# A change to a kernel

A Trainium2 kernel in raw Bass. Each change is traced through the code before it is run; then its result is given, and at the end why.

## The inputs

From the reference program:

~~~python
D_MODEL = 1024
BATCH = 1
SEQ = 512
DEPTH = 2
N_EVEN = (DEPTH + 1) // 2
N_ODD = DEPTH // 2
A_HEADS = 8
HEAD_DIM = 64
A_WIDTH = A_HEADS * HEAD_DIM
ATTN_BLOCK = 128
B_WIDTH = D_MODEL // 2
B_BLOCKS = 8
B_BLOCK_DIM = B_WIDTH // B_BLOCKS
CONV_WIDTH = 4
RG_C = 8.0
IN_AB = 3 * A_WIDTH + A_HEADS + 2 * B_WIDTH
C_WIDTH = 2 * D_MODEL
C_GROUPS = 8
C_GROUP_DIM = C_WIDTH // C_GROUPS
C_CHUNK = 128
MEM_LEN = 256
X_HEADS = 4
X_HEAD_DIM = D_MODEL // X_HEADS
N_GROUPS = 4
EXPERTS_PER_GROUP = 8
N_EXPERTS = N_GROUPS * EXPERTS_PER_GROUP
TOP_K = 2
D_EXPERT = D_MODEL // 2
EPS = 1e-6
kernel_name = "hybrid_fox_rglru_gmlp_hmoe"
~~~

The reference program's inputs, by name, type and shape:

~~~text
x: float32 [1, 512, 1024]
mem: float32 [1, 256, 1024]
norm_mix: float32 [2, 1024]
norm_cross: float32 [2, 1024]
norm_mem: float32 [2, 1024]
norm_ffn: float32 [2, 1024]
ab_w_in: float32 [1, 1024, 2568]
ab_f_bias: float32 [1, 8]
ab_q_gain: float32 [1, 64]
ab_k_gain: float32 [1, 64]
ab_conv_w: float32 [1, 4, 512]
ab_conv_b: float32 [1, 512]
ab_wa: float32 [1, 8, 64, 64]
ab_ba: float32 [1, 512]
ab_wx: float32 [1, 8, 64, 64]
ab_bx: float32 [1, 512]
ab_lambda: float32 [1, 512]
ab_w_out: float32 [1, 1024, 1024]
c_w_in: float32 [1, 1024, 4096]
c_b_in: float32 [1, 4096]
c_v_gain: float32 [1, 2048]
c_w_s: float32 [1, 8, 128, 128]
c_b_s: float32 [1, 8, 128]
c_w_out: float32 [1, 2048, 1024]
x_wq: float32 [2, 1024, 1024]
x_wkv: float32 [2, 1024, 2048]
x_wo: float32 [2, 1024, 1024]
x_q_gain: float32 [2, 256]
x_k_gain: float32 [2, 256]
moe_wg: float32 [2, 1024, 4]
moe_bg: float32 [2, 4]
moe_we: float32 [2, 1024, 32]
moe_be: float32 [2, 32]
moe_w_gate: float32 [2, 32, 1024, 512]
moe_w_up: float32 [2, 32, 1024, 512]
moe_w_down: float32 [2, 32, 512, 1024]
~~~

## The kernel

This version passes the check below. Parts that the changes do not touch are left out, as marked.

~~~python
from contextlib import ExitStack
import concourse.bass as bass
from concourse import mybir
F32 = mybir.dt.float32
F32R = mybir.dt.float32r
U32 = mybir.dt.uint32
I32 = mybir.dt.int32
ACT = mybir.ActivationFunctionType
ALU = mybir.AluOpType
AX = mybir.AxisListType
P = 128
D = 1024
KD = D // P
T = 512
TM = T // P
MEM = 256
MM = MEM // P
# ... lines 18 to 23 left out
X_HEADS, X_DIM = 4, 256
# ... lines 25 to 59 left out
def dense_plan():
    plan, unit = {}, 0
    for layer in range(LAYERS):
        dense = ([("in", 10), ("out", 4)] if layer % 2 == 0 else [("cin", 16), ("cout", 8)])
        for name, units in dense + [("kv", 6), ("xq", 4), ("kv3", 2), ("xo", 4)]:
# ... lines 65 to 98 left out
def first_step(name, layer, c):
    return STEP0["kv3", layer] if (name, c) == ("kv", 3) else STEP0[name, layer] + steps_of(name) * c
def round_plan():
    names, half = [], {}
    for l in range(LAYERS):
        names += [("nmix", l, m) for m in range(TM)]
        if l % 2 == 0:
# ... lines 106 to 112 left out
            names += [("out", l, 1)] + [("nmem", l, m) for m in range(MM)]
            half.update({("out", l, 1): 0, ("nmem", l, 0): 1, ("nmem", l, 1): 1})
        else:
            names += [("cin", l, 0), ("rrow", l, 0)] + [("cin", l, c) for c in range(1, 8)]
            names += [("mix", l, 0), ("cout", l, 0), ("cout", l, 1)] + [("nmem", l, m) for m in range(MM)]
# ... lines 118 to 120 left out
        names += [("kv", l, 0), ("ncross", l, 0), ("kv", l, 1), ("ncross", l, 1), ("kv", l, 2), ("ncross", l, 2), ("ncross", l, 3)]
        names += [("xq", l, 0), ("xkT", l, 0), ("xkT", l, 1), ("xq", l, 1)]
        names += [("kv", l, 3)]
        half.update({("nmix", l, m): l for m in range(TM)})
        half.update({("ncross", l, m): 0 if m == 1 else 1 for m in range(TM)})
        half.update({("kv", l, 0): 1, ("kv", l, 1): 0, ("kv", l, 2): 1, ("xkT", l, 0): 1, ("xkT", l, 1): 1})
        names += [("xo", l, c) for c in range(2)]
        half.update({("xq", l, 0): 0, ("xq", l, 1): 1, ("kv", l, 3): 0, ("xo", l, 0): 0, ("xo", l, 1): 1})
# ... lines 129 to 137 left out
    return {name: i for i, name in enumerate(names)}, half, nth
# ... lines 139 to 141 left out
DENSE = ("in", "out", "cin", "cout", "kv", "xq", "xo")
# ... lines 143 to 148 left out
GAIN_OF = {"in": "mix", "cin": "mix", "kv": "mem", "kv3": "mem", "xq": "cross"}
PACK = {}
PACKED = 0
for _name, _parts, _shape in (("fbias", A_HEADS, (1,)), ("qg", A_DIM, (1,)), ("kg", A_DIM, (1,)),
                              ("convw", P, (4, CONV)), ("convb", P, (4,)), ("bab", P, (4,)), ("bxb", P, (4,)),
                              ("lam", P, (4,)), ("xqg", P, (LAYERS, 2)), ("xkg", P, (LAYERS, 2)),
# ... lines 155 to 161 left out
def program(nc, A, out):
    ctx = ExitStack()
    with ctx:
# ... lines 165 to 171 left out
        def sb(name, shape, dt=F32, over=None, skip=0):
            if over is None:
                off = at[0]
                at[0] += -(-width(shape) // 32) * 32
            else:
                off = spot[over][0] + skip
                assert skip + width(shape) <= spot[over][1], (name, over)
            spot[name] = (off, width(shape))
            return nc.alloc_sbuf_tensor_at(name, shape, dt, offset=off)
        def sem(name):
            return ctx.enter_context(nc.semaphore(name))
        x = sb("x", [P, TM, D])
        ring = sb("ring", [P, RING, UNIT])
        split_buf = sb("split_buf", [P, 2 * STAGE * 512])
        wh = sb("wh", [P, STAGE, 512], F32R, over="split_buf")
        wl = sb("wl", [P, STAGE, 512], F32R, over="split_buf", skip=STAGE * 2048)
        slot6 = sb("slot6", [P, UNIT], over="split_buf")
# ... lines 189 to 197 stand in the diff
        ones = sb("ones", [P, P], F32R)
        causal = sb("causal", [P, P], F32R)
        identr = sb("identr", [P, P], F32R)
        ckey = sb("ckey", [P, TM * A_HEADS])
        iota = sb("iota", [P, SLOTS])
        ids = sb("ids", [P, EXPERTS])
        fold = sb("fold", [2 * ROUTES, ROUTES])
        halfp = sb("halfp", [P, 32])
        columns_of = sb("columns_of", [P, 8])
        onecol, slot_no = columns_of[:, 0:1], columns_of[:, 1:3]
        wcol = columns_of[:, 4:6]
# ... lines 209 to 222 left out
        extra = sb("extra", [P, 16384])
        small = sb("small", [P, PACKED])
        assert at[0] <= nc.sbuf_usable_end, (at[0], nc.sbuf_usable_end)
        junk = sb("junk", [P, D], over="work")
        prob = sb("prob", [P, 4, MEM], over="work")
# ... lines 228 to 237 left out
        xqg, xkg, gcol, ub, vg, rbias = sm("xqg"), sm("xkg"), sm("gcol"), sm("ub"), sm("vg"), sm("rbias")
# ... lines 239 to 248 left out
        E = 1024
# ... lines 250 to 259 left out
        pt2 = sb("pt2", [P, PT_COLS], over="nat")
        pt3 = sb("pt3", [P, PT_COLS], over="extra", skip=56 * E)
        negcr = sb("negcr", [P, T], F32R, over="nat", skip=5 * E)
# ... lines 263 to 265 left out
        qn = sb("qn", [P, TM, A_W], over="nat")
        xcT = sb("xcT", [P, 4, T], over="gain")
        iT = sb("iT", [P, 4, T], over="extra", skip=16 * E)
        aT = sb("aT", [P, 4, T], over="gain")
# ... lines 270 to 275 left out
        v1 = sb("v1", [P, TM, C_W], over="extra", skip=0)
        uT = sb("uT", [P, 16, T], over="extra", skip=32 * E)
        gh = sb("gh", [P, 16, T], F32R, over="acts")
        gl = sb("gl", [P, 16, T], F32R, over="extra", skip=32 * E)
        vbias = sb("vbias", [P, 2048], over="nat")
        wsT = sb("wsT", [P, C_GROUPS, P], over="wblk")
        wsn = sb("wsn", [P, C_GROUPS, P], over="extra", skip=28 * 1024)
        bs = sb("bs", [P, C_GROUPS, P], over="work", skip=4096)
        gt = sb("gt", [P, 2, T], over="work")
        vjunk = sb("vjunk", [P, T], over="extra", skip=36 * E)
        mem = sb("mem", [P, MM, D], over="nat")
        mem_junk = sb("mem_junk", [P, D], over="wblk")
# ... lines 288 to 296 stand in the diff
        gmax = sb("gmax", [P, TM], over="extra", skip=21 * E)
        gbest = sb("gbest", [P, TM, 4], over="extra", skip=21 * E + 128)
        gcode = sb("gcode", [P, TM, 4], over="extra", skip=21 * E + 256)
        gtop = sb("gtop", [P, TM], over="extra", skip=21 * E + 384)
        ge = sb("ge", [P, TM, 4], over="extra", skip=21 * E + 448)
        gee = sb("gee", [P, TM, 4], over="extra", skip=21 * E + 512)
        gw = sb("gw", [P, TM, 1], over="extra", skip=21 * E + 576)
        goff = sb("goff", [P, TM, 4], over="extra", skip=21 * E + 640)
        em8 = sb("em8", [P, TM, 8], over="extra", skip=21 * E + 832)
        ei8 = sb("ei8", [P, TM, 8], U32, over="extra", skip=22 * E)
        w01 = sb("w01", [P, TM, 2], over="extra", skip=22 * E + 128)
        ed = sb("ed", [P, TM, 1], over="extra", skip=22 * E + 192)
# ... lines 309 to 321 left out
        yh = sb("yh", [P, D], F32R, over="acts", skip=0)
        yl = sb("yl", [P, D], F32R, over="acts", skip=4 * E)
# ... lines 324 to 334 left out
        tabw = sb("tabw", [P, EXPERTS, TM, 4], F32R, over="nat")
# ... lines 336 to 341 left out
        xnl = sb("xnl", [P, TM, D], F32R, over="extra", skip=32 * E)
        xnh = sb("xnh", [P, TM, D], F32R, over="extra", skip=48 * E)
        ps = ctx.enter_context(nc.psum_tensor("ps", [P, 8, 512], F32))
# ... lines 345 to 349 left out
        consts_ready = sem("consts_ready")
        params = sem("params_loaded")
        x_loaded = [sem(f"x_loaded{m}") for m in range(TM)]
        squares = sem("squares")
        norm_rstd = sem("norm_rstd")
        var_ready, rstd_ready = sem("var_ready"), sem("rstd_ready")
        hi_ready = sem("hi_ready")
        sq_ready, sq_used = sem("sq_ready"), sem("sq_used")
        heads_ready = sem("heads_ready")
        res_added = sem("res_added")
        out_stored = sem("out_stored")
        S = {n: sem(n) for n in (
# ... lines 362 to 368 stand in the diff
            "h_ready hT_done hT_ready yh_ready y_split mixed y_added half_down half_mixed half_out"
        ).split()}
        over_full = [sem(f"over_full{l}") for l in range(LAYERS)]
        over_step = [sem(f"over_step{l}") for l in range(LAYERS)]
        chain, achain, pchain = sem("dve_chain"), sem("act_chain"), sem("pool_chain")
        settled = sem("settled")
        block = ctx.enter_context(nc.Block())
        x_in = A["x"].rearrange("b (m p) d -> p (b m) d", p=P)
        x_out = out.rearrange("b (m p) d -> p (b m) d", p=P)
        mem_in = A["mem"].rearrange("b (m p) d -> p (b m) d", p=P)
        IN_COL = [0, A_W, 3 * A_W + A_HEADS, 2 * A_W, 3 * A_W + A_HEADS + B_W]
        def kcols(w, c0, n):
            return w[:, c0:c0 + n].rearrange("(k p) n -> p k n", p=P)
        def dense_unit(name, l, u):
            if name == "cout":
                c, part = divmod(u, 4)
                return kcols(A["c_w_out"][0], 512 * c, 512)[:, 4 * part:4 * part + 4], 512
            c = u // 2
            w, col = {"in": (A["ab_w_in"][0], IN_COL[c % 5]),
                      "out": (A["ab_w_out"][0], 512 * c),
                      "cin": (A["c_w_in"][0], 512 * ((c + 4) % 8)),
                      "kv": (A["x_wkv"][l], 512 * c),
# ... lines 391 to 397 left out
        def expert_unit(l, q, j):
            stage, p = divmod(j, 2)
# ... lines 400 to 423 left out
        def thin_view(part):
            return thin_w[:, 0:KD * 2 * ROUTES].rearrange("p (k n) -> p k n", n=2 * ROUTES)[:, :, part * ROUTES:(part + 1) * ROUTES]
        def by_row(v):
            return v.rearrange("p (c k) -> p k c", k=KD)
        def half_by_row(v, c):
            return by_row(v)[:, :, 64 * c:64 * (c + 1)]
        def half_row(v, c):
            return v.rearrange("p (k c) -> p k c", k=KD)[:, :, 64 * c:64 * (c + 1)]
        def after(eng, s, n):
            if not isinstance(n, int) or n > 0:
                eng.wait_ge(s, n)
# ... lines 435 to 440 stand in the diff
            return 4 * HALF[name] + (TURN_BANK[name[:2]][name[2]] if name[:2] in TURN_BANK else 0)
        def round_done(eng, name):
            if name[0] in DENSE:
                eng.wait_ge(w_used, first_step(*name) + steps_of(name[0]))
            else:
                eng.wait_ge(acc_done, PLAIN[name] + 1)
            return first_bank(name)
        def took(name):
            return taken[HALF[name]]
        def wait_taken(eng, name):
            eng.wait_ge(taken[HALF[name]], NTH[name] + 1)
# ... lines 452 to 457 left out
        def gain_of_step(t):
            for (name, l), t0 in STEP0.items():
                if t0 <= t < t0 + STEPS * PLAN[name, l][1]:
                    if name not in GAIN_OF:
                        return None
                    at_ = (KINDS.index(GAIN_OF[name]) * LAYERS + l) * KD + (t - t0) % KD
# ... lines 464 to 477 left out
        def split_lo(dve, pos, upto):
            for t in range(pos, upto):
# ... lines 480 to 482 left out
                if g is None:
                    dve.tensor_tensor(wl[:, t % STAGE, :], ring[:, SLOT[unit], 512 * s:512 * (s + 1)],
                                      wh[:, t % STAGE, :].bitcast(F32), ALU.subtract).then_inc(wl_ready, 1)
                else:
                    dve.scalar_tensor_tensor(out=wl[:, t % STAGE, :], in0=ring[:, SLOT[unit], 512 * s:512 * (s + 1)], scalar=g,
                                             in1=wh[:, t % STAGE, :].bitcast(F32), op0=ALU.mult, op1=ALU.subtract)\
                       .then_inc(wl_ready, 1)
            return max(pos, upto)
        def unit_of_step(t):
            for key, t0 in STEP0.items():
                if t0 <= t < t0 + STEPS * PLAN[key][1]:
                    return PLAN[key][0] + (t - t0) // STEPS, (t - t0) % STEPS
            raise AssertionError(t)
        N_STEPS = _steps
        items_x = [(h, i) for h in range(X_HEADS) for i in range(TM)]
        N_ITEMS = len(items_x)
        SCORES, SCORE_BANK, PT_BANK, Q_BANK, O_BANK = 3, (2, 0, 1), (4, 7), (2, 3, 2, 3, 3, 3, 3, 3), 5
# ... lines 500 to 508 left out
        @block.sync
        def _(sp):
            def free_slot(unit, l):
                user = USED_BY[unit]
                if user is not None:
                    dense, moe = units_before(user + 1)
                    if dense > units_before(user)[0]:
                        sp.wait_ge(wl_ready, STEPS * dense)
                    else:
                        sp.wait_ge(stage_used, (moe + 1) // 2)
                elif SLOT[unit] == RING:
                    sp.wait_ge(w_used, STEPS * units_before(unit)[0])
# ... lines 521 to 528 stand in the diff
                    sp.wait_ge(S["o_done"], X_HEADS * (l + 1))
                elif SLOT[unit] in (RING + 5, RING + 6, ONCE):
                    if SLOT[unit] == RING + 6:
                        sp.wait_ge(w_used, STEPS * units_before(unit)[0])
                    sp.wait_ge(acc_done, PLAIN["route", l, 0] + 1)
            def load_dense(name, l, u):
                free_slot(u, l)
                src, cols = dense_unit(name, l, u - PLAN[name, l][0])
                sp.dma_start(slot(u, cols), src).then_inc(ring_full[SLOT[u]], 16)
            sp.dma_start(x[:, 0, :], x_in[:, 0, :]).then_inc(x_loaded[0], 16)
            load_dense("in", 0, 0)
            for m in range(1, TM):
                sp.dma_start(x[:, m, :], x_in[:, m, :]).then_inc(x_loaded[m], 16)
            for (name, l), (u0, n) in PLAN.items():
# ... lines 543 to 546 left out
                for q in range(PAIRS):
                    for j in range(2 * STAGES):
# ... lines 549 to 551 left out
                        if SLOT[u] == RING + 6:
                            n = UNIT // cols // 2
                            for part, half in enumerate(slot_halves(u, cols)):
                                sp.dma_start(half, src[:, n * part:n * (part + 1)]).then_inc(ring_full[SLOT[u]], 16)
                        else:
                            sp.dma_start(slot(u, cols), src).then_inc(ring_full[SLOT[u]], 16)
                if l + 1 < LAYERS:
                    load_dense("cin", l + 1, PLAN["cin", l + 1][0])
                sp.wait_ge(S["tab_ready"], l + 1)
                n = sp.value_load(mosti[0:1, 0:1], min_val=0, max_val=T)
                with sp.If(n > CAP):
                    with sp.Fori(1, PASSES) as c:
                        with sp.If(n > c * CAP):
                            sp.wait_ge(stage_used, STAGES * PAIRS * (l + 1))
                            with sp.Fori(0, PAIRS) as e:
                                for part, k in enumerate((0, 10, 12)):
                                    sp.wait_ge(over_step[l], c * (OVER * PAIRS) + e * OVER + (1 - OVER * PAIRS + k))
                                    for j in range(4):
                                        src, cols = expert_unit(l, e, 4 * part + j)
                                        sp.dma_start(slot(u0 + OVER_AT[j], cols), src).then_inc(over_full[l], 16)
                            sp.wait_ge(over_step[l], c * (OVER * PAIRS) + 1)
                            settle(sp)
                        sp.nop()
                sp.nop()
            for m in range(TM):
                sp.wait_ge(S["half_out"], TM * (LAYERS - 1) + m + 1)
                sp.dma_start(x_out[:, m, 0:512], x[:, m, 0:512]).then_inc(out_stored, 16)
            sp.wait_ge(out_stored, 2 * 16 * TM)
        @block.tensor
        def _(pe):
# ... lines 582 to 585 left out
            def dense(name, l, c, hi, lo, flip=False, rows=TM, ready=None, between={}, k0=0, lead=None):
                b = begin((name, l, c))
                steps = steps_of(name)
                t0 = first_step(name, l, c)
                def step(k, tiles):
                    for m in tiles:
                        for i, (w, a) in enumerate(((wh, hi), (wl, hi), (wh, lo))):
                            flags = dict(start=(k == 0 and i == 0), stop=(k == steps - 1 and i == 2))
                            if flip:
                                mm = pe.matmul(ps[:, b + m, 0:T], w[:, (t0 + k) % STAGE, m * P:(m + 1) * P],
                                               a[:, k, :], **flags)
                            else:
                                mm = pe.matmul(ps[:, b + m, :], a[:, (k + k0) % steps, m * P:(m + 1) * P],
                                               w[:, (t0 + k) % STAGE, :], **flags)
                    return mm
                if lead:
                    for m in range(rows):
                        for k in range(STAGE):
                            lead(m, k)
                            pe.wait_ge(wl_ready, t0 + k + 1)
# ... lines 606 to 608 left out
                for k in range(STAGE if lead else 0, steps):
                    if k in between:
                        between[k]()
                    pe.wait_ge(wl_ready, t0 + k + 1)
# ... lines 613 to 656 left out
            def thin_f(l):
                b = begin(("f", l, 0))
                pe.wait_ge(S["small_lo"], 1)
                for k in range(KD):
                    for i, (part, a) in enumerate(((0, ah), (1, ah), (0, al))):
# ... lines 662 to 730 left out
            def fox(l):
# ... lines 732 to 747 left out
                def tops(r):
                    def run():
                        b = begin(("top", l, r))
                        if r == 0:
                            wait_taken(pe, ("kT", l, 0))
                            pe.wait_ge(S["c_rows"], 1)
                        g, tiles = TOPS[r]
                        for t, i in enumerate(tiles):
# ... lines 756 to 759 left out
                        for t, i in enumerate(tiles):
# ... lines 761 to 774 left out
                def scores(u):
                    g, j = FOX_UNITS[u]
                    n = T - j * P
                    if u >= 2:
                        pe.wait_ge(S["fe_done"], 2 * (u - 1))
# ... lines 780 to 786 left out
                    mm.then_inc(S["fs_done"], 1)
                def values(u):
                    g, j = FOX_UNITS[u]
                    pe.wait_ge(S["fe_done"], 2 * (u + 1))
                    if j == 0 and g >= 2:
                        pe.wait_ge(S["fo_copied"], g - 1)
# ... lines 793 to 798 left out
                    if j == TM - 1:
                        mm.then_inc(S["fo_done"], 1)
# ... lines 801 to 825 left out
                dense("out", l, 0, ah, al, k0=4,
                      ready=lambda k: pe.wait_ge(S["rec_lo"], k + 1) if k < 4 else pe.wait_ge(S["fo_lo"], k - 3))
                pe.wait_ge(S["fo_copied"], A_PAIRS)
                dense("out", l, 1, ah, al, k0=4, between={5: lambda: norm_T("nmem", l, range(MM))})
            def gmlp(l):
# ... lines 831 to 861 left out
                dense("cout", l, 1, gh, gl, between={6: lambda: norm_T("nmem", l, range(MM))})
            def cross(l):
                nc = lambda m: lambda: norm_T("ncross", l, [m])
                dense("kv", l, 0, mh, ml, rows=MM)
                dense("kv", l, 1, mh, ml, rows=MM, between={2: nc(0)})
                dense("kv", l, 2, mh, ml, rows=MM, between={2: nc(1), 6: nc(2)})
                n0 = (2 if l == 0 else 6)
                def k_turn(r):
                    def run():
                        pe.wait_ge(heads_ready, n0 + 2)
                        b = begin(("xkT", l, r))
                        for j in range(4):
                            for m in range(MM):
                                mm = pe.transpose(ps[:, b + j, m * P:(m + 1) * P],
                                                  xkn[:, m, (4 * r + j) * P:(4 * r + j + 1) * P], ident[:, :])
                        mm.then_inc(acc_done, 1)
                    return run
                dense("xq", l, 0, ah, al, lead=tile_ready("ncross", l, {(1, 0): 3}), between={4: k_turn(0), 6: k_turn(1)})
                dense("xq", l, 1, ah, al)
                t0, h0, q0 = N_ITEMS * l, X_HEADS * l, KD * l
# ... lines 882 to 900 stand in the diff
                    if n >= 2:
                        pe.wait_ge(S["pt_copied"], t0 + n - 1)
                    for j in range(MM):
                        mm = pe.transpose(ps[:, PT_BANK[n % 2], j * P:(j + 1) * P], prob[:, n % 4, j * P:(j + 1) * P],
                                          ident[:, :])
                    mm.then_inc(S["pt_done"], 1)
                def values(h):
                    pe.wait_ge(S["pt_copied"], t0 + TM * (h + 1))
                    if h:
                        pe.wait_ge(S["o_copied"], 2 * (h0 + h))
                    for half in range(2):
                        for j in range(MM):
                            mm = pe.matmul(ps[:, O_BANK + half, :],
                                           xv[:, j, h * X_DIM + half * P:h * X_DIM + (half + 1) * P], ptX[h % 2][:, j, :],
                                           start=(j == 0), stop=(j == MM - 1))
                    mm.then_inc(S["o_done"], 1)
# ... lines 917 to 921 left out
                dense("kv", l, 3, mh, ml, rows=MM, between={1: turns(0, 1), 5: turns(2, 3)})
                scores(0)
                half_taken(pe, ("xo", l, 0), 0)
                for n in range(1, SCORES):
                    scores(n)
                half_taken(pe, ("xo", l, 0), 1)
                for n in range(N_ITEMS):
                    if n + SCORES < N_ITEMS:
                        scores(n + SCORES)
                    if n + 1 < N_ITEMS:
# ... lines 932 to 936 left out
                def heads_out(h):
                    return lambda: pe.wait_ge(S["o_copied"], 2 * (h0 + h + 1))
                def first():
                    pe.wait_ge(S["p_done"], t0 + N_ITEMS)
                    heads_out(0)()
                def last_values():
                    values(X_HEADS - 1)
                    heads_out(1)()
                dense("xo", l, 0, ah, al, between={0: first, 1: lambda: transposes(N_ITEMS - 1), 2: last_values, 4: heads_out(2),
                                                   6: heads_out(3)})
                dense("xo", l, 1, ah, al, between={5: lambda: first_turns(l)})
            def gather(b, bank, block):
                n = filled(b)
                for kk in range(2):
                    k = 2 * block + kk
                    for m in range(TM):
                        for i, a in enumerate((xnh, xnl)):
                            mm = pe.matmul(by_expert(ps[:, bank, kk * 256:(kk + 1) * 256], n), a[:, m, k * P:(k + 1) * P],
# ... lines 955 to 966 left out
            def mix_half(q, m, bank, half):
                for i, a in enumerate((yh, yl)):
# ... lines 969 to 1001 left out
            def experts(l):
# ... lines 1003 to 1021 left out
                def first_gathers():
                    pe.wait_ge(S["xn_hi"], 2 * TM * (l + 1))
                    def add_half(a, low, m, block):
                        bank = FIRST_BANKS[block]
                        for kk in range(2):
                            k = 2 * block + kk
                            mm = pe.matmul(ps[:, bank, kk * 256:(kk + 1) * 256], a[:, m, k * P:(k + 1) * P],
                                           oh[:, 0, m, :], start=(m == 0 and not low and kk == 0),
                                           stop=(m == TM - 1 and low and kk == 1))
# ... lines 1031 to 1085 left out
                def last_mix(q):
                    pe.wait_ge(S["selT_ready"], q0 + q + 1)
                    pe.wait_ge(S["y_added"], 4 * (q0 + q))
                    for half in range(2):
                        pe.wait_ge(S["y_split"], 2 * (q0 + q) + half + 1)
                        for m in range(TM):
                            for i, a in enumerate((yh, yl)):
# ... lines 1093 to 1135 left out
                with pe.If(n > CAP):
                    pe.wait_ge(S["y_added"], TM * PAIRS * (l + 1))
                    with pe.Fori(1, PASSES) as c:
                        with pe.If(n > c * CAP):
                            with pe.Fori(0, PAIRS) as e:
# ... lines 1141 to 1144 left out
                                for k in range(KD):
                                    for m in range(TM):
                                        for i, a in enumerate((xnh, xnl)):
# ... lines 1148 to 1192 left out
        def _(act):
            pos = [0]
            links = [0]
            def link(ins):
                links[0] += 1
                ins.then_inc(achain, 1)
                act.wait_ge(achain, links[0])
            def split(key, c, between=None):
                first = first_step(*key, c)
                for s in sorted(between or {}):
                    pos[0] = split_hi(act, pos[0], first + s)
                    between[s]()
                pos[0] = split_hi(act, pos[0], first + steps_of(key[0]))
# ... lines 1206 to 1208 left out
            def tile_square(kind, src, m, throwaway):
# ... lines 1210 to 1212 left out
                act.activation(throwaway[:, :], src[:, m, :], ACT.Square, scale=float(D) ** -0.5,
# ... lines 1214 to 1230 left out
            def mem_squares(l):
                act.wait_ge(S["mem_loaded"], 16 * (l + 1))
                for m in range(MM):
# ... lines 1234 to 1242 left out
            def copy_out(name, dst, tiles, kind):
                b = round_done(act, name)
                act.wait_ge(norm_rstd, nats_upto(kind, name[1]))
                for m in tiles:
                    kw = dict(scale=rnorm[:, KINDS.index(kind), m:m + 1])
                    ins = act.activation(dst(m), ps[:, b + m, :], ACT.Copy, **kw)
                    if m == tiles[-1] and m == (MM if name[0] == "kv" else TM) - 1:
                        ins.then_inc(took(name), 1)
            def fox(l, square):
# ... lines 1252 to 1272 left out
                def q_out():
# ... lines 1274 to 1277 left out
                    act.wait_ge(S["rows_clear"], 1)
                    act.activation(negcr[0:A_HEADS, :], negc[:, :], ACT.Copy).then_inc(S["c_rows"], 1)
# ... lines 1280 to 1288 left out
                split(("in", l), 3, {0: q_round, 1: q_out, 3: k_copy})
# ... lines 1290 to 1293 left out
                act.wait_ge(S["rows_clear"], 2)
# ... lines 1295 to 1299 left out
                for g, (dst, bias) in enumerate(((xbT, bab), (iT, bxb))):
# ... lines 1301 to 1316 left out
                def exps(u):
                    g, j = FOX_UNITS[u]
                    act.wait_ge(S["fs_done"], u + 1)
                    if j == 0 and g >= 2:
                        act.wait_ge(S["fo_done"], g - 1)
                    for e in range(2):
                        h = j * A_HEADS + 2 * g + e
                        act.activation(fox_pt(g, e, j), ps[:, fox_scores(u) + e, 0:T - j * P], ACT.Exp,
                                       bias=ckey[:, h:h + 1]).then_inc(S["fe_done"], 1)
                def output_hi(g):
                    act.wait_ge(S["fo_copied"], g + 1)
                    act.activation(ah[:, g, :], ov[:, g % 2, :], ACT.Copy).then_inc(S["fo_hi"], 1)
                def rec_his():
                    act.wait_ge(S["fo_done"], A_PAIRS - 1)
# ... lines 1331 to 1343 left out
                for m in range(MM):
                    tile_hi(("nmem", l, m), mh, m, KD)
            def gmlp(l, square):
# ... lines 1347 to 1379 left out
                split(("cout", l), 1, {10 + m: (lambda m=m: tile_hi(("nmem", l, m), mh, m, KD)) for m in range(MM)})
            def cross(l):
                split(("kv", l), 0, {3 + 2 * m: (lambda m=m: x_square(2 * l, m)) for m in range(TM - 1)})
                nc_hi = lambda m: lambda: tile_hi(("ncross", l, m), ah, m, KD)
                split(("kv", l), 1, {1: lambda: x_square(2 * l, TM - 1), 4: lambda: head_squares(("kv", l, 0), MM, X_DIM), 7: nc_hi(0)})
                split(("kv", l), 2, {4: lambda: head_squares(("kv", l, 1), MM, X_DIM), 7: nc_hi(1)})
                split_next()
                copy_out(("kv", l, 2), lambda m: xv[:, m, 0:512], range(MM), "mem")
# ... lines 1388 to 1391 left out
                t0, h0, q0 = N_ITEMS * l, X_HEADS * l, KD * l
                def turned(j):
                    act.wait_ge(S["q_turned"], q0 + j + 1)
                    act.activation(xqT[:, j, :], ps[:, Q_BANK[j], :], ACT.Copy, scale=xqg[:, l, j % 2:j % 2 + 1])\
                       .then_inc(S["q_out"], 1)
# ... lines 1397 to 1402 left out
                split(("kv", l), 3, {3: squares(0, 1), 4: squares(2, 3), 5: turns(0, 1), 7: turns(2, 3)})
                split_next(STAGE - 1)
                copy_out(("kv", l, 3), lambda m: xv[:, m, 512:1024], range(MM), "mem")
                split_next(1)
                def exps(n):
                    act.wait_ge(S["mx_done"], t0 + n + 1)
                    if n >= 4:
                        act.wait_ge(S["pt_done"], t0 + n - 3)
                    act.activation(prob[:, n % 4, :], ps[:, SCORE_BANK[n % SCORES], 0:MEM], ACT.Exp, bias=nmax[:, n:n + 1],
                                   accum_out=rsum[:, n:n + 1]).then_inc(S["p_done"], 1)
                def copies(n):
                    h, i = items_x[n]
                    act.wait_ge(S["pt_done"], t0 + n + 1)
                    if h >= 2:
                        act.wait_ge(S["o_done"], h0 + h - 1)
                    act.activation(ptX[h % 2][:, :, i * P:(i + 1) * P],
                                   ps[:, PT_BANK[n % 2], 0:MEM].rearrange("p (j n) -> p j n", n=P),
                                   ACT.Copy).then_inc(S["pt_copied"], 1)
                def output_hi(h, part):
                    act.wait_ge(S["o_done"], h0 + h + 1)
                    act.activation(ah[:, 2 * h + part, :], ps[:, O_BANK + part, :], ACT.Copy).then_inc(S["o_hi"], 1)
                def last_hi():
                    for part in range(2):
                        output_hi(X_HEADS - 1, part)
                for n in range(2):
                    exps(n)
                for n in range(N_ITEMS):
                    if n + 2 < N_ITEMS:
# ... lines 1431 to 1439 left out
                def square(c, m):
                    after(act, S["half_squares"], n + TM * c + m)
                    act.activation(half_junk[:, :], x[:, m, 512 * c:512 * (c + 1)], ACT.Square, scale=float(D) ** -0.5,
# ... lines 1443 to 1477 left out
            def experts(l):
# ... lines 1479 to 1481 left out
                if l + 1 < LAYERS:
                    act.wait_ge(S["ws_turned"], 1)
                    for j, bank in enumerate(WS_BANKS):
# ... lines 1485 to 1490 left out
                def gathered(b, block, bank):
                    act.wait_ge(S["x_gathered"], 4 * (b0 + b) + block + 1)
                    for kk in range(2):
                        k = 2 * block + kk
                        n = filled(b)
                        ins = act.activation(by_expert(xg[:, b % 2, k, :], n), by_expert(ps[:, bank, kk * 256:(kk + 1) * 256], n),
# ... lines 1497 to 1552 left out
            for i, kind in enumerate(KINDS):
# ... lines 1554 to 1572 left out
        def _(dve):
            pos = [0]
            links = [0]
            def link(ins):
                links[0] += 1
                ins.then_inc(chain, 1)
                dve.wait_ge(chain, links[0])
            def split(key, c, between=None):
                first = first_step(*key, c)
                for s in sorted(between or {}):
                    pos[0] = split_lo(dve, pos[0], first + s)
                    between[s]()
                pos[0] = split_lo(dve, pos[0], first + steps_of(key[0]))
# ... lines 1586 to 1598 left out
            def tile_lo(name, hi, lo, m, kts):
# ... lines 1600 to 1603 left out
                dve.tensor_tensor(lo[:, 0:kts, m * P:(m + 1) * P], src,
                                  hi[:, 0:kts, m * P:(m + 1) * P].bitcast(F32), ALU.subtract).then_inc(took(name), 1)
# ... lines 1606 to 1641 left out
            def fox(l):
# ... lines 1643 to 1646 left out
                dve.tensor_tensor(thin_view(1)[:, :, 0:A_HEADS], wsmall[:, :, 0:A_HEADS],
                                  thin_view(0)[:, :, 0:A_HEADS].bitcast(F32), ALU.subtract).then_inc(S["small_lo"], 1)
# ... lines 1649 to 1654 left out
                link(dve.tensor_scalar(xqg[:, :, :], xqg[:, :, :], float(X_DIM) ** -0.5, None, ALU.mult))
# ... lines 1656 to 1669 left out
                def f_sums():
                    dve.wait_ge(S["f_ln"], 2)
                    link(dve.tensor_tensor(zf[:, :], zf[:, :], ef[:, :], ALU.subtract))
                    dve.tensor_tensor_scan(negc[:, :], onecol[0:A_HEADS, :].to_broadcast([A_HEADS, T]), zf[:, :], 0.0,
                                           ALU.mult, ALU.subtract).then_inc(S["negc_ready"], 1)
                    link(dve.tensor_tensor(spl[:, :], lam2[:, :], spl[:, :], ALU.subtract))
# ... lines 1676 to 1688 left out
                def maxima(r):
                    g, tiles = TOPS[r]
                    b = round_done(dve, ("top", l, r))
                    for t, i in enumerate(tiles):
# ... lines 1693 to 1758 left out
                def output(g):
                    dve.wait_ge(S["fo_done"], g + 1)
                    after(dve, S["fo_copied"], g)
                    dve.reciprocal(osum[:, :], ps[:, fox_out(g) + 1, :]).then_inc(S["fo_ready"], 1)
                    dve.wait_ge(S["fo_ready"], g + 1)
                    after(dve, S["fo_hi"], g - 1)
                    after(dve, S["fo_lo"], g - 1)
                    dve.tensor_tensor(ov[:, g % 2, :], ps[:, fox_out(g), :], osum[:, :], ALU.mult).then_inc(S["fo_copied"], 1)
                def output_lo(g):
                    dve.wait_ge(S["fo_copied"], g + 1)
                    dve.wait_ge(S["fo_hi"], g + 1)
                    dve.tensor_tensor(al[:, g, :], ov[:, g % 2, :], ah[:, g, :].bitcast(F32),
                                      ALU.subtract).then_inc(S["fo_lo"], 1)
# ... lines 1772 to 1783 left out
                for m in range(4):
                    dve.wait_ge(S["rec_hi"], m + 1)
                    dve.tensor_tensor(al[:, 4 + m, :], gbT[:, m, :], ah[:, 4 + m, :].bitcast(F32),
                                      ALU.subtract).then_inc(S["rec_lo"], 1)
# ... lines 1788 to 1792 left out
                for m in range(MM):
                    tile_lo(("nmem", l, m), mh, ml, m, KD)
            def gmlp(l):
# ... lines 1796 to 1848 left out
                def gated(*kts):
                    def run():
                        for kt in kts:
                            r, j = divmod(kt, 2)
# ... lines 1853 to 1869 left out
                between = {10 + m: (lambda m=m: tile_lo(("nmem", l, m), mh, ml, m, KD)) for m in range(MM)}
                between[3] = lambda: residual(("cout", l, 0), 512, False)
                split(("cout", l), 1, between)
            def cross(l):
                last = ("out", l, 1, 512) if l % 2 == 0 else ("cout", l, 1, 512)
                args = (MM, 2, X_DIM)
                xkh = lambda c: lambda: head_scales(("kv", l, c), *args, lambda m: xkn[:, m, 512 * c:512 * (c + 1)])
                split(("kv", l), 0, {3 + m: (lambda m=m: residual(last[:3], last[3], True, (m,))) for m in range(TM)})
                nc_lo = lambda m: lambda: tile_lo(("ncross", l, m), ah, al, m, KD)
                split(("kv", l), 1, {4: lambda: head_means(("kv", l, 0), *args), 6: xkh(0), 8: nc_lo(0)})
                split(("kv", l), 2, {4: lambda: head_means(("kv", l, 1), *args), 6: xkh(1), 8: nc_lo(1)})
                split_next()
                wait_taken(dve, ("kv", l, 2))
                for m in range(2, TM):
                    nc_lo(m)()
                def k_out(r):
                    def run():
                        b = round_done(dve, ("xkT", l, r))
# ... lines 1888 to 1893 stand in the diff
                xqh = lambda c: lambda: head_scales(("xq", l, c), *args, lambda m: xqn[:, m, 512 * c:512 * (c + 1)])
# ... lines 1895 to 1903 stand in the diff
                       .then_inc(S["mx_done"], 1)
                def normalise(n):
                    dve.wait_ge(S["p_done"], t0 + n + 1)
                    link(dve.reciprocal(rinv[:, n:n + 1], rsum[:, n:n + 1]))
                    dve.tensor_scalar(prob[:, n % 4, :], prob[:, n % 4, :], rinv[:, n:n + 1], None,
                                      ALU.mult).then_inc(S["pn_done"], 1)
                def output_lo(h, part):
                    dve.wait_ge(S["o_hi"], 2 * (h0 + h) + part + 1)
                    dve.tensor_tensor(al[:, 2 * h + part, :], ps[:, O_BANK + part, :],
                                      ah[:, 2 * h + part, :].bitcast(F32), ALU.subtract).then_inc(S["o_copied"], 1)
                def last_lo():
                    for part in range(2):
                        output_lo(X_HEADS - 1, part)
                for n in range(SCORES):
                    maxima(n)
                for n in range(N_ITEMS):
# ... lines 1920 to 1925 stand in the diff
                def small_scale():
                    dve.wait_ge(S[f"small_loaded{l + 1}"], 32)
                    dve.tensor_tensor(wsmall[:, :, :], wsmall[:, :, :],
                                      gcol[:, l, :].unsqueeze(2).to_broadcast([P, KD, ROUTES]), ALU.mult)\
                       .then_inc(S["small_scaled"], 1)
                def half_added():
                    b = round_done(dve, ("xo", l, 0))
                    for m in range(TM):
                        dve.tensor_tensor(x[:, m, 0:512], ps[:, b + m, :], x[:, m, 0:512], ALU.add).then_inc(S["x_half"], 1)
                    dve.engine_nop().then_inc(took(("xo", l, 0)), 1)
                def low(c, m):
                    dve.wait_ge(S["xt_hi"], 2 * TM * l + TM * c + m + 1)
                    bank = m if c == 0 else m % 3
                    dve.tensor_tensor(al[:, 4 * c:4 * c + 4, m * P:(m + 1) * P],
                                      ps[:, bank, :].rearrange("p (k n) -> p k n", n=P),
                                      ah[:, 4 * c:4 * c + 4, m * P:(m + 1) * P].bitcast(F32), ALU.subtract)\
# ... lines 1942 to 1961 left out
            def small_lo(l):
                dve.wait_ge(S["small_hi"], l + 2)
                dve.tensor_tensor(thin_view(1), wsmall[:, :, :], thin_view(0).bitcast(F32), ALU.subtract)\
                   .then_inc(S["small_lo"], 1)
            def route(l):
# ... lines 1967 to 1982 left out
                link(dve.scalar_tensor_tensor(out=gcode[:, :, :], in0=gbest[:, :, :], scalar=float(2 * GROUPS),
                                              in1=ids[:, 0:GROUPS].unsqueeze(1).to_broadcast(four),
                                              op0=ALU.mult, op1=ALU.subtract))
                link(dve.tensor_reduce(gtop[:, :], gcode[:, :, :], AX.X, ALU.max))
                link(dve.tensor_tensor(goff[:, :, :], gtop[:, :].unsqueeze(2).to_broadcast(four), gcode[:, :, :], ALU.subtract))
# ... lines 1988 to 2002 left out
                dve.tensor_tensor(ge[:, :, :], lg[:, :, 0:GROUPS], gmax[:, :].unsqueeze(2).to_broadcast(four),
                                  ALU.subtract).then_inc(S["g_sub"], 1)
                dve.tensor_tensor(ed[:, :, :], em8[:, :, 1:2], em8[:, :, 0:1], ALU.subtract).then_inc(S["e_sub"], 1)
# ... lines 2006 to 2025 left out
            def split_table():
# ... lines 2027 to 2030 left out
                dve.tensor_tensor(tabw[:, :, :, 1], tab[:, :, :, 1], tabw[:, :, :, 0].bitcast(F32), ALU.subtract)
                dve.tensor_tensor(tabw[:, :, :, 3], each, tabw[:, :, :, 2].bitcast(F32), ALU.subtract)
# ... lines 2033 to 2041 left out
            def rows_out(l):
                for i, rows in enumerate((table_rows, scale_rows)):
# ... lines 2044 to 2064 left out
            def results_lo():
                return dve.tensor_tensor(yl[:, :], ps[:, Y:Y + 2, :].rearrange("p a n -> p (a n)"), yh[:, :].bitcast(F32),
                                         ALU.subtract)
            def result_lo(half):
                part = slice(512 * half, 512 * (half + 1))
                return dve.tensor_tensor(yl[:, part], ps[:, Y + half, :], yh[:, part].bitcast(F32), ALU.subtract)
# ... lines 2071 to 2073 left out
            def xn_lo(l, c, m):
                dve.wait_ge(S["xn_hi"], 2 * TM * l + TM * c + m + 1)
                dve.tensor_tensor(half_row(xnl[:, m, :], c), half_by_row(x[:, m, :], c), half_row(xnh[:, m, :], c).bitcast(F32),
                                  ALU.subtract).then_inc(S["xn_lo"], 1)
# ... lines 2078 to 2197 left out
        def _(pool):
            links = [0]
            def link(ins):
                links[0] += 1
                ins.then_inc(pchain, 1)
                pool.wait_ge(pchain, links[0])
# ... lines 2204 to 2210 left out
            def xn_low(l, c, m):
                pool.wait_ge(S["xn_hi"], 2 * TM * l + TM * c + m + 1)
                pool.tensor_tensor(half_row(xnl[:, m, :], c), half_by_row(x[:, m, :], c), half_row(xnh[:, m, :], c).bitcast(F32),
                                   ALU.subtract).then_inc(S["xn_low"], 1)
# ... lines 2215 to 2258 left out
            for l in range(LAYERS):
# ... lines 2260 to 2262 left out
                if l % 2 == 0:
# ... lines 2264 to 2268 left out
                    pool.memset(negcr[:, :].bitcast(F32), 0.0).then_inc(S["rows_clear"], 1)
                    round_done(pool, ("kT", l, 0))
                    pool.memset(negm[:, :].bitcast(F32), 0.0).then_inc(S["rows_clear"], 1)
                    pool.wait_ge(S["rec_ready"], 4)
                    pool.wait_ge(S["fo_done"], A_PAIRS)
# ... lines 2274 to 2281 left out
                norm_power("mem", MM)
                if l % 2:
                    for kt in range(16):
                        pool.wait_ge(S["gt_hi"], kt + 1)
                        pool.tensor_tensor(gl[:, kt, :], gt[:, kt % 2, :], gh[:, kt, :].bitcast(F32),
                                           ALU.subtract).then_inc(S["gt_lo"], 1)
                norm_power("cross", TM)
                power(2 * MM, "mem", MM)
                power(2 * MM, "mem", MM)
                power(2 * TM, "cross", TM)
                power(2 * TM, "cross", TM)
                pool.wait_ge(S["o_copied"], 2 * X_HEADS * (l + 1))
# ... lines 2294 to 2312 left out
def layout(inputs):
# ... lines 2314 to 2329 left out
    for name, key in (("xqg", "x_q_gain"), ("xkg", "x_k_gain"), ("gcol", "norm_ffn")):
# ... lines 2331 to 2334 left out
    for j, key in enumerate(("ab_wa", "ab_wx")):
# ... lines 2336 to 2340 left out
def kernel(**inputs):
# ... lines 2342 to 2346 left out
    out = nc.dram_tensor("out_x", (1, T, D), F32, kind="ExternalOutput").ap()
# ... lines 2348 to 2350 left out
~~~

## The check

Each version is built for the chip and then run in the instruction-level simulator with its race detector on. The run must end, and the outputs must be finite and agree with the reference within bounds. A version can fail by a data race, a semaphore race, a deadlock, NaN or inf, wrong values, a read of memory that it has not written, or a refusal by the build. The simulator fills memory that was never written with NaN and refuses most reads of bytes that still belong to an earlier tile.

## Change 1, to the kernel above

~~~diff
--- before.py
+++ after.py
@@ -189,9 +189,10 @@
         acts = sb("acts", [P, 8192])
         ah = sb("ah", [P, KD, T], F32R, over="acts")
         al = sb("al", [P, KD, T], F32R, over="acts", skip=16384)
-        nat = sb("nat", [P, 2, D])
+        pages = sb("pages", [P, 4, D])
+        nat = sb("nat", [P, 2, D], over="pages")
         slot7 = sb("slot7", [P, UNIT], over="nat")
-        gain = sb("gain", [P, 2, D])
+        gain = sb("gain", [P, 2, D], over="pages", skip=8192)
         slot8 = sb("slot8", [P, UNIT], over="gain")
         ident = sb("ident", [P, P])
         before = sb("before", [P, P], F32R)
@@ -288,9 +289,11 @@
         mh = sb("mh", [P, KD, MEM], F32R, over="extra", skip=0)
         ml = sb("ml", [P, KD, MEM], F32R, over="extra", skip=8 * E)
         xkn = sb("xkn", [P, MM, D], over="extra", skip=24 * E)
-        xkT = sb("xkT", [P, KD, MEM], over="extra", skip=32 * E)
+        xkT = sb("xkT", [P, KD, MEM], F32R, over="extra", skip=32 * E)
+        xkl = sb("xkl", [P, MM, D], F32R, over="extra", skip=24 * E)
         xv = sb("xv", [P, MM, D], over="extra", skip=40 * E)
-        xqT = sb("xqT", [P, KD, T], over="extra", skip=48 * E)
+        xqT = sb("xqT", [P, KD, T], F32R, over="extra", skip=48 * E)
+        xql = sb("xql", [P, KD, T], F32R, over="pages")
         xqn = sb("xqn", [P, TM, D], over="extra", skip=16 * E)
         ptX = [sb(f"ptX{h}", [P, MM, T], over="extra", skip=4 * h * E) for h in range(2)]
         lg = sb("lg", [P, TM, 36], over="extra", skip=20 * E)
@@ -362,7 +365,7 @@
             "small_loaded0 small_loaded1 small_loaded2 small_hi small_lo "
             "f_z f_e f_ln negc_ready v_ready xb_ready sp_e sp_ln xc_ready rg_sig rg_l rg_exp rg_var "
             "rg_sqrt rec_ready rec_hi rec_lo gate_ready "
-            "rows_clear c_rows fs_done fe_done fo_done fo_copied fo_ready fo_hi fo_lo q_turned q_out s_done mx_done p_done pn_done pt_done pt_copied o_done o_hi o_copied "
+            "rows_clear c_rows fs_done fe_done fo_done fo_copied fo_ready fo_hi fo_lo q_turned q_out q_low s_done mx_done p_done pn_done pt_done pt_copied o_done o_hi o_copied "
             "gains_loaded gains_loaded2 gains_turned gains_ready f_scaled k_rounded k_copied gb_scaled u_scaled u_out blocks_loaded mem_loaded spatial_done v_pre v_out vbias_loaded bs_loaded v_scaled ws_loaded ws_masked ws_turned wsT_ready gt_ready gt_hi gt_lo "
             "g_sub g_exp e_sub e_exp cnt_ready tab_ready "
             "small_scaled x_half xt_turned xt_hi xt_lo half_squares x_rstd xn_hi xn_lo xn_low lg_copied oh_tile oh_ready x_gathered xg_ready rows_src rows_turned rows_ready selT_ready wcol_ready silu_done logit_tile "
@@ -435,6 +438,9 @@
         def nats_upto(kind, l):
             done = NORMS[:NORMS.index((kind, l)) + 1]
             return sum(MM if k == "mem" else TM for k, _ in done)
+        def key_low(j):
+            r, i = divmod(j, 4)
+            return xkl[:, i // 2, 512 * r + MEM * (i % 2):512 * r + MEM * (i % 2 + 1)]
         def settle(eng):
             eng.sem_inc(settled, 1)
         def first_bank(name):
@@ -521,8 +527,10 @@
                 elif SLOT[unit] == RING + 1:
                     sp.wait_ge(acc_done, PLAIN["nmem", l, MM - 1] + 1)
                     sp.wait_ge(squares, nats_upto("mem", l))
+                    sp.wait_ge(S["s_done"], N_ITEMS * (l + 1))
                 elif SLOT[unit] == RING + 2:
                     sp.wait_ge(S["rec_ready"], 4)
+                    sp.wait_ge(S["s_done"], N_ITEMS * (l + 1))
                 elif SLOT[unit] == RING + 3:
                     sp.wait_ge(S["pt_done"], N_ITEMS * (l + 1))
                 elif SLOT[unit] == RING + 4:
@@ -882,19 +890,21 @@
                 def turn(j):
                     pe.wait_ge(heads_ready, n0 + 3 + j // 4)
                     if j >= 2:
-                        pe.wait_ge(S["q_out"], q0 + (j - 1 if j < 4 else j))
+                        pe.wait_ge(S["q_low"], q0 + (j - 1 if j < 4 else j))
                     for m in range(TM):
                         mm = pe.transpose(ps[:, Q_BANK[j], m * P:(m + 1) * P], xqn[:, m, j * P:(j + 1) * P], ident[:, :])
                     mm.then_inc(S["q_turned"], 1)
                 def scores(n):
                     h, i = items_x[n]
                     if i == 0:
-                        pe.wait_ge(S["q_out"], q0 + max(2 * h + 2, 4))
+                        pe.wait_ge(S["q_low"], q0 + max(2 * h + 2, 4))
                     if n >= SCORES:
                         pe.wait_ge(S["p_done"], t0 + n - SCORES + 1)
                     for kk in range(2):
-                        mm = pe.matmul(ps[:, SCORE_BANK[n % SCORES], 0:MEM], xqT[:, 2 * h + kk, i * P:(i + 1) * P],
-                                       xkT[:, 2 * h + kk, :], start=(kk == 0), stop=(kk == 1))
+                        j = 2 * h + kk
+                        for t, (q_, k_) in enumerate(((xqT, xkT[:, j, :]), (xqT, key_low(j)), (xql, xkT[:, j, :]))):
+                            mm = pe.matmul(ps[:, SCORE_BANK[n % SCORES], 0:MEM], q_[:, j, i * P:(i + 1) * P], k_,
+                                           start=(j % 2 == 0 and t == 0), stop=(j % 2 == 1 and t == 2))
                     mm.then_inc(S["s_done"], 1)
                 def transposes(n):
                     pe.wait_ge(S["pn_done"], t0 + n + 1)
@@ -1888,6 +1898,11 @@
                         for j in range(4):
                             ins = dve.tensor_scalar(xkT[:, 4 * r + j, :], ps[:, b + j, 0:MEM], xkg[:, l, j % 2:j % 2 + 1],
                                                     None, ALU.mult)
+                        link(ins)
+                        for j in range(4):
+                            ins = dve.scalar_tensor_tensor(out=key_low(4 * r + j), in0=ps[:, b + j, 0:MEM],
+                                                           scalar=xkg[:, l, j % 2:j % 2 + 1],
+                                                           in1=xkT[:, 4 * r + j, :].bitcast(F32), op0=ALU.mult, op1=ALU.subtract)
                         ins.then_inc(took(("xkT", l, r)), 1)
                     return run
                 args = (TM, 2, X_DIM)
@@ -1895,9 +1910,21 @@
                 split(("xq", l), 0, {6: k_out(0), 8: k_out(1)})
                 split(("xq", l), 1, {3: lambda: head_means(("xq", l, 0), *args), 5: xqh(0)})
                 means = lambda *ms: lambda: head_means(("xq", l, 1), ms, 2, X_DIM)
-                split(("kv", l), 3, {3: means(0, 1), 4: means(2, 3), 7: xqh(1)})
+                t0, h0, q0 = N_ITEMS * l, X_HEADS * l, KD * l
+                def query_low(j):
+                    dve.wait_ge(S["q_out"], q0 + j + 1)
+                    dve.scalar_tensor_tensor(out=xql[:, j, :], in0=ps[:, Q_BANK[j], :], scalar=xqg[:, l, j % 2:j % 2 + 1],
+                                             in1=xqT[:, j, :].bitcast(F32), op0=ALU.mult, op1=ALU.subtract)\
+                       .then_inc(S["q_low"], 1)
+                def first_lows():
+                    query_low(0)
+                    query_low(1)
+                def next_lows():
+                    query_low(2)
+                    query_low(3)
+                    xqh(1)()
+                split(("kv", l), 3, {3: means(0, 1), 4: means(2, 3), 6: first_lows, 7: next_lows})
                 split_next()
-                t0, h0 = N_ITEMS * l, X_HEADS * l
                 def maxima(n):
                     dve.wait_ge(S["s_done"], t0 + n + 1)
                     dve.tensor_reduce(nmax[:, n:n + 1], ps[:, SCORE_BANK[n % SCORES], 0:MEM], AX.X, ALU.max, negate=True)\
@@ -1920,6 +1947,8 @@
                     normalise(n)
                     if n + SCORES < N_ITEMS:
                         maxima(n + SCORES)
+                    if n % 2 and n < 8:
+                        query_low(4 + n // 2)
                     if n % TM >= 2 and n > TM:
                         output_lo(n // TM - 1, n % TM - 2)
                 split(("xo", l), 0, {4: last_lo})
~~~

### Trace

1. Hunks in order.
- Tiles: `pages` [P,4,D] replaces `nat` and `gain`, which become its halves (skip 0 and 8192).
- Tiles: `xkT` and `xqT` become F32R. `xkl` [P,MM,D] is new at `extra` skip 24*E, and `xql` [P,KD,T] is new over `pages`.
- Semaphore `q_low` is new.
- `key_low(j)` is a view of `xkl`.
- SP: the RING+1 and RING+2 cases gain `s_done` waits.
- PE: `turn` and `scores` wait on `q_low`, and a score becomes six F32R matmuls.
- DVE `k_out`: a `link`, then four key-low writes.
- DVE kv 3: `query_low`, `first_lows` and `next_lows`; `t0, h0` move up and `q0` is new there.
- DVE item loop: `query_low(4 + n // 2)` at odd n below 8.

2. Space. `nat` and `gain` took 8192 bytes each per partition, and `pages` takes 16384. `xql` is 8*512*4 = 16384 bytes, so it fits exactly and the total is unchanged. `xkl` is 2*1024*4 = 8192 bytes at 24*E with E = 1024, so it occupies 24576 to 32768 of `extra`. `xkT` (32*E, 8192 bytes) and `xqT` (48*E, 16384 bytes) keep their sizes.

3. `pages` as a home for `xql`. Does someone still read `nat` when `query_low(0)` writes it? The mem rows there feed the nmem transposes and the mem squares. `query_low(0)` waits `dve.wait_ge(S["q_out"], q0 + j + 1)`, which follows `q_turned`, which PE issues after the nmem rounds and the matmuls of kv 0 to kv 2 made from them. ACT issues that `q_out` after its squares on a queue that the Trainium skill calls strict FIFO. In the other direction, the loads into `slot7` and `slot8` now wait `s_done >= 16*(l+1)`: one increment per item, 16 items per layer, and the last score is the last reader of `xql`. This closes for the printed users. The slot assignments are left out, so whether a dense unit can sit in these slots cannot be read. RING needs all earlier dense `w_used` and RING+3 needs all `pt_done`, which suggests expert units loaded after the dense ones.

4. `k_out`, key lows. r=0, j=0..3: `key_low` gives `xkl[:,0,0:256]`, `[0,256:512]`, `[1,0:256]`, `[1,256:512]`. r=1 gives the same rows at columns 512:1024. Does this destroy `xkn` that PE still needs? Turn r reads `xkn[:, m, (4r+j)*P : ...]`, which is columns 512r to 512r+512 of both rows. `round_done` proves that those transposes are finished, and r=0 leaves the columns of r=1 alone. `link(ins)` orders the `xkT` writes before they are read as `in1`. `in0` is PSUM and `in1` is SBUF, so only one tensor comes from PSUM. The writes are sound at this point.

5. Who else owns bytes 24576 to 32768 between these writes and the scores? An unchanged line in the tile hunk reads `xqn = sb("xqn", [P, TM, D], over="extra", skip=16 * E)`. Its size is 4*1024*4 = 16384 bytes, so it spans 16384 to 32768. Row m=2 of `xqn` starts at 24576 and row m=3 at 28672. These are rows 0 and 1 of `xkl`, with the same columns.

6. Order of those writes on DVE. The xq 0 split runs `{6: k_out(0), 8: k_out(1)}`. The xq 1 split then runs `5: xqh(0)`, and `next_lows` ends with `xqh(1)()`. `xqh(c)` calls `head_scales` with `args = (TM, 2, X_DIM)` and destination `xqn[:, m, 512 * c:512 * (c + 1)]`, so the rows are m = 0..3.
- `xqh(0)` writes rows 2 and 3, columns 0:512. That is `xkl[:, 0:2, 0:512]`, or `key_low(0..3)`.
- `xqh(1)` writes columns 512:1024, which is `key_low(4..7)`.
All eight key-low pieces are therefore replaced by normalised queries. The older use was sound because `xkn` was dead once both turns were done; `xkl` prolongs that lifetime up to the last score.

7. Could a score read `key_low` before it is overwritten? `scores(0)` (h=0, j=0,1) waits `q_low >= q0 + 4`. `query_low(3)` runs in kv 3, after `xqh(0)` in the xq 1 split. So `key_low(0)`, `xkl[:,0,0:256]`, already holds columns 0:256 of `xqn` row 2. For h=1, j=2,3 hold row 3. For h=2, `scores(8)` needs `q_low >= q0 + 6`, which DVE gives at n=3, after `xqh(1)`. For h=3, the eighth low comes at n=7. Every score sees overwritten data, and no later instruction rewrites the lows.

8. Is that a race rather than a wrong value? The reads wait for a DVE increment that DVE issues after the overwriting instructions, and its queue is strict FIFO. Heads 0 and 1 wait for a `query_low` that follows `xqh(0)`; heads 2 and 3 wait for ones that follow `xqh(1)`. The two writers of the bytes are both DVE, with the chained `head_means` of xq 0 between the first pair. The overwrite is ordered, so the result is deterministic.

9. Size of the error. The middle term should be q times the rounding residue of k, a tiny correction. It becomes q times normalised query entries of order one, with a contraction over 128 partitions twice per head, so it is comparable with the score itself. The data is finite and written, and the softmax subtracts its own maximum through `nmax`, so no NaN follows. The attention weights change grossly in both layers.

10. Deadlock in kv 3. PE at step 1 runs turns 0 and 1, which need only `heads_ready` from `xqh(0)`. ACT copies them at step 5, and DVE runs lows 0 and 1 at step 6. PE at step 5 waits `q_low >= 1` for turn 2 and `>= 2` for turn 3. DVE must split steps up to 5 first, and a stage several steps deep is already freed by PE by then. ACT copies turns 2 and 3 at step 7, DVE takes lows 2 and 3 and then runs `xqh(1)`, and `heads_ready` for turn 4 follows. No cycle appears, though the value of STAGE is left out.

11. Item loop. Lows 4 to 7 come at n = 1, 3, 5, 7. `scores(8)` is issued at n=5 and needs 6 lows; `scores(12)` is issued at n=9 and needs 8. The counts suffice. Turns 4 to 7 share bank 3, and turn j waits `q_low >= j`, so each bank is read by ACT and DVE before its reuse. The PE loop lines that place these turns are left out.

12. Score matmuls. `start` holds at even j, t=0, and `stop` at odd j, t=2, so there is one group of six matmuls over one 256-column output. Both operands are F32R in all six.

13. Ranking. The alias of `xkl` with `xqn` rows 2 and 3 is certain on every schedule and first bites in `scores(0)` of layer 0. Hidden slot assignments could add a stall, but nothing printed shows one. The forecast is a finite output that differs from the reference beyond the bounds.

Verdict before the run: it gives wrong values (chance of passing: 4 in 100).

### Result

The version read memory that it had not written, or went out of bounds.

~~~text
RuntimeError: Attempt to read data for sbuf tensor xkl_142 (id: 99) accessed memory that's potentially conflicting with
  - xqn_146 (line 180, 
~~~

## Trying a fix

Steps 5 and 6 found this fault: the refused reader `xkl_142` is `key_low`, and `xqn_146` is the tile whose rows 2 and 3 replaced it. The printed message is cut after "line 180". `xqn` must shrink to one reused half, leaving `xkl` its own bytes.

~~~diff
--- before.py
+++ after.py
@@ -295,5 +295,5 @@
         xqT = sb("xqT", [P, KD, T], F32R, over="extra", skip=48 * E)
         xql = sb("xql", [P, KD, T], F32R, over="pages")
-        xqn = sb("xqn", [P, TM, D], over="extra", skip=16 * E)
+        xqn = sb("xqn", [P, TM, 512], over="extra", skip=16 * E)
         ptX = [sb(f"ptX{h}", [P, MM, T], over="extra", skip=4 * h * E) for h in range(2)]
         lg = sb("lg", [P, TM, 36], over="extra", skip=20 * E)
@@ -893,5 +893,6 @@
                         pe.wait_ge(S["q_low"], q0 + (j - 1 if j < 4 else j))
                     for m in range(TM):
-                        mm = pe.transpose(ps[:, Q_BANK[j], m * P:(m + 1) * P], xqn[:, m, j * P:(j + 1) * P], ident[:, :])
+                        mm = pe.transpose(ps[:, Q_BANK[j], m * P:(m + 1) * P], xqn[:, m, (j % 4) * P:(j % 4 + 1) * P],
+                                          ident[:, :])
                     mm.then_inc(S["q_turned"], 1)
                 def scores(n):
@@ -1907,5 +1908,5 @@
                     return run
                 args = (TM, 2, X_DIM)
-                xqh = lambda c: lambda: head_scales(("xq", l, c), *args, lambda m: xqn[:, m, 512 * c:512 * (c + 1)])
+                xqh = lambda c: lambda: head_scales(("xq", l, c), *args, lambda m: xqn[:, m, 0:512])
                 split(("xq", l), 0, {6: k_out(0), 8: k_out(1)})
                 split(("xq", l), 1, {3: lambda: head_means(("xq", l, 0), *args), 5: xqh(0)})
~~~

The halved `xqn` takes 8192 bytes, 16*E to 24*E, and ends where `xkl` begins. Its second filling is ordered: `next_lows` runs `query_low(3)` before `xqh(1)`, and the `q_out` it awaits follows turns 0 to 3. No semaphore count changes. Remaining risks are left-out users of `xqn`, of bytes 24*E to 32*E before the last score, and slot loads into `pages` in layer 1. These weigh less than the closed overlap. Chance of passing: 77 in 100.

The patched version passed the check.

The run confirms that the three hunks together cure the fault: the key lows keep their bytes up to the last score, and all eight query lows stay. No hunk was tested alone, and a chip run was not made. Given up is room for both query halves at once: `xqh(1)` must now follow turns 0 to 3, an order that `next_lows` already had. The sentence that `xqn` must shrink said too much: whether `xkl` would have found room over another tile cannot be read, because part of the tile list is left out.

## Why change 1 failed

The deciding rule comes from the check, which refuses most reads of bytes that still belong to an earlier tile; the overlap itself comes from the code. Before the change these bytes held `xkn`, last read by the key turns before `xqn` took them, and no later reader needed the old data. A chip would be harmed too: by the code's order PE would multiply by query values instead of key residues (not run).

The trace in hindsight. Steps 5 to 7 reached the true cause with right byte counts. Step 9 went wrong: "The data is finite and written" assumed that the simulator would let PE read `xkl` after `xqn` had written the bytes. Two names over one range, with the other name written last, meant a refusal before any value could be compared. Step 13's forecast of a finite output, and the verdict of wrong values, fall with step 9.

Step 8 also rested in part on left-out code. It called `head_means` "chained" though its body is left out. The Trainium skill's VectorE page warns that issue order alone does not make a same-engine read-after-write safe, but PE's reads here wait for a DVE increment. Printed support is the semaphore path: `turn` waits `pe.wait_ge(heads_ready, n0 + 3 + j // 4)`, then come `q_turned`, `q_out` and `q_low`, on which `scores` waits. That `xqh` supplies `heads_ready` is likely, its increment being left out.

The same path carries the patched version: `query_low(3)` waits for a `q_out` that follows turns 0 to 3, so `xqh(1)` may refill the halved `xqn`.

To carry over. When a change places a new tile over a dead one, list every other tile on those bytes up to the new tile's last read. In this simulator, most reads of bytes that another name wrote last are refused before any wrong value shows.
